# A change to a kernel

A Trainium2 kernel in raw Bass. Each change is traced through the code before it is run; then its result is given, and at the end why.

## The inputs

From the reference program:

~~~python
D_MODEL = 1024
BATCH = 1
SEQ = 512
DEPTH = 1
N_META = 16
HEAD_DIM = 64
SB_HEADS = D_MODEL // (2 * HEAD_DIM)
RW_HEADS = D_MODEL // (2 * HEAD_DIM)
SB_WIDTH = SB_HEADS * HEAD_DIM
RW_WIDTH = RW_HEADS * HEAD_DIM
DECAY_LORA = 64
AAA_LORA = 64
GATE_LORA = 128
RW_SHIFT_WIDTH = 3 * RW_WIDTH + DECAY_LORA + AAA_LORA + GATE_LORA
P_IN = 3 * SB_WIDTH + RW_SHIFT_WIDTH + 2 * D_MODEL
D_FF = -(-8 * D_MODEL // (3 * 256)) * 256
Q_BLOCK = 128
RMS_EPS = 1e-6
GN_EPS = 64e-5
kernel_name = 'hybrid_stickbreak_rwkv7_block'
_drawn_inputs = setup_inputs
def setup_inputs(seed: int = 0) -> dict:
    key = jax.random.key(seed)
    ks = jax.random.split(key, 26)
    nrm = lambda k, shape, s: jax.random.normal(k, shape, jnp.float32) * s
    L = DEPTH
    return {
        'x': nrm(ks[0], (BATCH, SEQ, D_MODEL), 1.0),
        'meta_tokens': nrm(ks[1], (N_META, D_MODEL), 1.0),
        'norm_mix_pre': 1.0 + nrm(ks[2], (L, D_MODEL), 0.05),
        'norm_mix_post': 1.0 + nrm(ks[3], (L, D_MODEL), 0.05),
        'w_in': nrm(ks[4], (L, D_MODEL, P_IN), D_MODEL ** -0.5),
        'rw_shift_mu': jax.random.uniform(ks[5], (L, RW_SHIFT_WIDTH), jnp.float32),
        'rw_decay_up': nrm(ks[6], (L, DECAY_LORA, RW_WIDTH), 0.5 * DECAY_LORA ** -0.5),
        'rw_decay_base': jax.random.uniform(ks[7], (L, RW_WIDTH), jnp.float32, -6.0, -1.0),
        'rw_aaa_up': nrm(ks[8], (L, AAA_LORA, RW_WIDTH), AAA_LORA ** -0.5),
        'rw_aaa_base': nrm(ks[9], (L, RW_WIDTH), 0.1),
        'rw_gate_up': nrm(ks[10], (L, GATE_LORA, RW_WIDTH), GATE_LORA ** -0.5),
        'rw_k_k': 0.85 + nrm(ks[11], (L, RW_WIDTH), 0.1),
        'rw_k_a': 1.0 + nrm(ks[12], (L, RW_WIDTH), 0.1),
        'rw_r_k': nrm(ks[13], (L, RW_HEADS, HEAD_DIM), 0.1),
        'rw_ln_gain': 1.0 + nrm(ks[14], (L, RW_WIDTH), 0.05),
        'rw_ln_bias': nrm(ks[15], (L, RW_WIDTH), 0.02),
        'w_branch_sb': nrm(ks[16], (L, SB_WIDTH, D_MODEL), SB_WIDTH ** -0.5),
        'w_branch_rw': nrm(ks[17], (L, RW_WIDTH, D_MODEL), RW_WIDTH ** -0.5),
        'w_out': nrm(ks[18], (L, D_MODEL, D_MODEL), D_MODEL ** -0.5),
        'norm_ffn_pre': 1.0 + nrm(ks[19], (L, D_MODEL), 0.05),
        'norm_ffn_post': 1.0 + nrm(ks[20], (L, D_MODEL), 0.05),
        'w_ffn_gate': nrm(ks[21], (L, D_MODEL, D_FF), D_MODEL ** -0.5),
        'w_ffn_up': nrm(ks[22], (L, D_MODEL, D_FF), D_MODEL ** -0.5),
        'w_ffn_down': nrm(ks[23], (L, D_FF, D_MODEL), D_FF ** -0.5),
    }
def setup_inputs(seed=0):
    import zlib
    import numpy as np
    out = dict(_drawn_inputs(seed))
    spreads = {}
    factors = {'rw_decay_up': 5.002, 'rw_aaa_base': 2.815, 'rw_ln_bias': 5.548}
    for name, (base, spread) in spreads.items():
        noise = np.random.default_rng([zlib.crc32(name.encode()), seed]).standard_normal(out[name].shape)
        drawn = base * np.exp(spread * noise) if base else spread * noise
        out[name] = __import__('jax').numpy.asarray(drawn.astype(out[name].dtype))
    for name, factor in factors.items():
        out[name] = (out[name] * factor).astype(out[name].dtype)
    return out
~~~

## The kernel

This version passes the check below. Parts that the changes do not touch are left out, as marked.

~~~python
from contextlib import ExitStack
import concourse.bass as bass
from concourse import mybir
F32 = mybir.dt.float32
F32R = mybir.dt.float32r
U8 = mybir.dt.uint8
ALU = mybir.AluOpType
ACT = mybir.ActivationFunctionType
P = 128
D = 1024
SEQ = 512
META = 16
T = META + SEQ
HALF = T // 2
KT = D // P
HD = 64
PAIRS = 4
C = 64
PAD = C - META
NC_ = 1 + SEQ // C
TP = NC_ * C
LEVELS = 6
DFF = 2816
FT = DFF // P
QB = SEQ // P
RMS_EPS = 1e-6
GN_EPS = 64e-5
DEC = 0.6065306597126334
BIG_Z = 40.0
N_ZERO = 3
HIDDEN = -1e30
SQ, SK, SV, RR, RK, RV, XWA, XG, GSB, GRW = 0, 4, 8, 12, 16, 20, 24, 25, 26, 34
V_MU, V_DB, V_AB, V_KK, V_KA, V_RK, V_LG, V_LB = 0, 14, 18, 22, 26, 30, 34, 38
NVEC = 42
K_ID, K_TRI, K_CTRI, K_BLK, K_LT, K_LE, K_IST, K_RST = 0, 128, 256, 384, 512, 576, 640, 704
NK = K_RST + T
NB = LEVELS * C
RAW = 4
SPL = 2
BLOCKS = (4, 0, 1, 2, 3)
ORDER = [("xwa", XWA, 0), ("xg", XG, 0)]
# ... lines 42 to 44 left out
N_IN = len(ORDER)
AHEAD = 3
MERGE = []
# ... lines 48 to 52 left out
U_MIX = N_IN
U_OUT = U_MIX + 3 * KT
U_FFN = U_OUT + KT
U_DOWN = U_FFN + 2 * FT
N_UNITS = U_DOWN + FT
N_FFN_LOOP = 2 * FT // RAW
assert U_FFN % SPL == 0 and 2 * FT % RAW == 0 and RAW % SPL == 0
PREP_PE = ["decay", "aaa", "norm"]
PREP_ACT = ["sig", "ksq", "aaa", "inc", "inv", "exc", "rnorm"]
PREP_DVE = ["csum", "max", "recip", "kkn", "a", "bneg", "b", "k_a", "kmod", "rk"]
PREP_POOL = ["csum_x", "kk", "chunk", "r", "k"]
INV_ITEMS = {"A": (["A"], [], ["aab", "xt0", "arb"], ["ixt"]),
# ... lines 65 to 67 left out
SEQ_ITEMS = {"B": ([], [], [], ["bh"]),
# ... lines 69 to 71 left out
             "Z": (["Z"], ["z"], [], []),
             "SA": (["SA"], ["sa"], ["decay"], []),
             "S": (["OUT", "S"], ["out"], ["s"], [])}
ATT_ITEMS = {**{f"Q{_j}": ([f"Q{_j}"], [f"z{_j}"], [], [f"m{_j}"] if _j < 4 else []) for _j in range(5)},
             "M": ([], [], ["min1", "min0"], []),
             "E1": ([], ["exp1"], [], []), "E0": ([], ["exp0"], [], []),
             "L1": ([], ["ln1"], ["max1"], []), "L0": ([], ["ln0"], ["max0"], []),
             "H1": ([], [], ["hi1", "lo1"], []), "H0": ([], [], ["hi0", "lo0"], []),
             **{f"C{_j}": ([f"C{_j}"], [], [f"s{_j}"], []) for _j in range(5)},
             "V1": ([], ["w1"], [], []), "V0": ([], ["w0", "wm"], [], []),
             "O": (["O"], ["o"], [], [])}
ITEMS = {"inv": INV_ITEMS, "seq": SEQ_ITEMS, "att": ATT_ITEMS}
POST_ITEMS = {"mean": (["mean0", "mean1"], ["sq0", "sq1"], ["centre0", "centre1"], []),
              "var": (["var0", "var1"], ["root0", "root1"], ["recip0", "recip1"], []),
              "gate": (["gate0", "gate1"], ["gain0", "gain1"], ["norm0", "norm1"], ["bonus0", "bonus1"]),
              "out": ([], ["hi0", "hi1"], ["out0", "out1"], ["lo0", "lo1"])}
LATE = [("osb", 0), ("mean", 0), ("unit", 0), ("unit", 1), ("var", 0), ("mean", 1), ("unit", 2), ("gate", 0),
        ("out", 0), ("unit", 3), ("var", 1), ("unit", 4), ("gate", 1), ("out", 1), ("unit", 5)]
LATE += [("unit", i) for i in range(2 * AHEAD, len(MERGE))]
POST_PE, POST_ACT, POST_DVE, POST_POOL = (
    [("post", r, step) for item, r in LATE if item in POST_ITEMS for step in POST_ITEMS[item][e]] for e in range(4))
OUT_ORDER = (3, 0, 1, 2)
DOWN_ORDER = (2, 3, 0, 1)
HELD = 6
U_HELD = N_UNITS - HELD
def tail_steps(lists):
    return [f"{s}{t - i}" for t in range(QB + len(lists) - 1) for i, steps in enumerate(lists)
            if 0 <= t - i < QB for s in steps]
TAIL_1_ACT = ["sq0", "root0", "sq1", "root1", "sq_f0", "root_f0", "sq_f1", "root_f1",
              "sq2", "root2", "sq_f2", "root_f2", "sq3", "root3", "sq_f3", "root_f3"]
TAIL_1 = ["rec0", "z0", "res0", "rec1", "z1", "res1", "rec_f0", "xn0", "rec_f1", "xn1",
          "rec2", "z2", "res2", "rec_f2", "xn2", "rec3", "z3", "res3", "rec_f3", "xn3"]
TAIL_FFN = ["silu", "act", "hi", "lo"]
TAIL_2_ACT = tail_steps([["sq_a", "sq_b", "root"]])
TAIL_2 = tail_steps([["gain_a", "mean_a", "gain_b", "rec", "res_a", "res_b"]])
FFN_AT = len(TAIL_1)
LAST_AT = FFN_AT + FT * len(TAIL_FFN)
def after(steps, n, step):
    return n * len(steps) + steps.index(step) + 1
def mixing_order():
    heads = 2 * PAIRS
    att = [("att", 0, f"Q{j}") for j in range(5)]
    for h in range(heads):
# ... lines 115 to 142 left out
MIXING = mixing_order()
LAST_C = NC_ - 1
LEFT_OUT = [("seq", LAST_C, s) for s in ("T0", "T1", "S", "bh", "kh", "decay", "s")]
MIX_PE, MIX_ACT, MIX_DVE, MIX_POOL = (
    [(kind, n, step) for kind, n, item in MIXING for step in ITEMS[kind][item][e] if (kind, n, step) not in LEFT_OUT]
    for e in range(4))
def upto(steps, kind, n, step):
    return steps.index((kind, n, step)) + 1
def build(nc, x, meta, w_in, w_sb, w_rw, w_out, w_g, w_u, w_d, decay_up, aaa_up, gate_up,
          vecs, g_mix_pre, g_mix_post, g_ffn_pre, g_ffn_post, kf, kb, out):
    with ExitStack() as ctx:
        def sem(name):
            return ctx.enter_context(nc.semaphore(name))
# ... lines 156 to 158 left out
        def sb(name, shape, dt=F32):
            size = 1
            for n in shape[1:]:
                size *= n
            size *= 1 if dt == U8 else 4
            t = nc.alloc_sbuf_tensor_at(name, shape, dt, offset=cursor[0])
            cursor[0] += (size + 31) // 32 * 32
            assert cursor[0] <= end, (name, cursor[0], end)
            return t
# ... lines 168 to 183 left out
        h_hi = sb("h_hi", [P, KT, T], F32R)
        h_lo = sb("h_lo", [P, KT, T], F32R)
# ... lines 186 to 234 left out
        def st(name):
            return sb(name, [P, PAIRS, C])
# ... lines 237 to 243 left out
        NS = 1280 + SEQ
# ... lines 245 to 252 left out
        mg_hi = sb("merged_hi", [P, KT, SEQ], F32R)
        mg_lo = sb("merged_lo", [P, KT, SEQ], F32R)
# ... lines 255 to 267 left out
        def at(offset, name, shape, dt=F32):
            cursor[0] = offset
            return sb(name, shape, dt)
# ... lines 271 to 274 left out
        ztok = [at(ffn_at + n, f"z_tok{b}", [P, D]) for b, n in enumerate((20480, 53504, 57600, 78080))]
# ... lines 276 to 285 left out
        psum = ctx.enter_context(nc.psum_tensor("psum", [P, 8, 512], F32))
        def bank(b, n=512):
            return psum[:, b, 0:n]
        def both(b):
            return psum[:, b:b + 2, 0:HALF]
        def halves(ap):
            return ap.rearrange("p (a b) -> p a b", a=2)
        def quads(b, n):
            return psum[:, b, 0:PAIRS * n].rearrange("p (q n) -> p q n", q=PAIRS)
# ... lines 295 to 303 left out
        w_split = sem("w_split")
        w_used = sem("w_used")
# ... lines 306 to 310 left out
        n_hi = sem("norm_hi")
        n_lo = sem("norm_lo")
# ... lines 313 to 331 left out
        mrg_dve = sem("merge_dve")
# ... lines 333 to 337 left out
        tail_dve = sem("tail_dve")
        f_sig = sem("ffn_sig")
        stored = sem("stored")
        block = ctx.enter_context(nc.Block())
        def tile_of(w, f):
            return w[:, f * P:(f + 1) * P].rearrange("(k p) n -> p k n", p=P)
        def raw3(u, k=KT):
            return raw[u % RAW][:, 0:k * P].rearrange("p (k n) -> p k n", k=k)
        def load_unit(sp, u):
            if u >= RAW:
                sp.wait_ge(w_split, u - RAW + 1)
            if u < U_MIX:
                sp.dma_start(raw3(u), tile_of(w_in, ORDER[u][1])).then_inc(w_in_raw[u % RAW], 16)
            elif u < U_OUT:
                kind, j = MERGE[u - U_MIX]
                if kind == "branch":
                    half = KT // 2
                    sp.dma_start(raw3(u)[:, 0:half], tile_of(w_sb, j)).then_inc(w_in_raw[u % RAW], 16)
                    sp.dma_start(raw3(u)[:, half:KT], tile_of(w_rw, j)).then_inc(w_in_raw[u % RAW], 16)
                else:
                    f = (GSB if kind == "gate_sb" else GRW) + j
                    sp.dma_start(raw3(u), tile_of(w_in, f)).then_inc(w_in_raw[u % RAW], 16)
            elif u < U_FFN:
                k = u - U_OUT
                sp.dma_start(raw[u % RAW][:], w_out[k * P:(k + 1) * P, :]).then_inc(w_in_raw[u % RAW], 16)
            else:
                k = u - U_DOWN
                sp.dma_start(raw[u % RAW][:], w_d[k * P:(k + 1) * P, :]).then_inc(w_in_raw[u % RAW], 16)
        def split(u):
            if U_OUT + SPL <= u < U_FFN:
                return o_hi[u - U_OUT - SPL], o_lo[u - U_OUT - SPL]
            if U_HELD <= u < N_UNITS - SPL:
                return held_hi[u - U_HELD], held_lo[u - U_HELD]
            return w_hi[u % SPL], w_lo[u % SPL]
        def landed(u):
            n = sum(1 + (U_MIX <= v < U_OUT and MERGE[v - U_MIX][0] == "branch")
                    for v in range(u % RAW, u + 1, RAW))
            return 16 * n
        def hi_unit(act, u):
            act.wait_ge(w_in_raw[u % RAW], landed(u))
            if SPL <= u < U_OUT + SPL or U_FFN + SPL <= u < U_HELD:
                act.wait_ge(w_used, u - SPL + 1)
            elif U_FFN <= u < U_FFN + SPL:
                act.wait_ge(w_used, u - KT + 1)
            elif u >= N_UNITS - SPL:
                act.wait_ge(w_used, u - HELD + 1)
            nc.scalar.activation(split(u)[0][:], raw[u % RAW][:], ACT.Copy).then_inc(w_hi_done, 1)
        def lo_unit(dve, u):
            dve.wait_ge(w_hi_done, u + 1)
            hi, lo = split(u)
            nc.vector.tensor_sub(lo[:], raw[u % RAW][:], hi[:].bitcast(F32)).then_inc(w_split, 1)
        def products(u, w0, outs, xh, xl, kts, last=False):
            hi, lo = w_hi[u % SPL], w_lo[u % SPL]
            n = 0
            total = 3 * len(kts)
            for i, k in enumerate(kts):
                for w, xs in ((hi, xh), (hi, xl), (lo, xh)):
                    for o, (c0, c1) in outs:
                        mm = nc.tensor.matmul(o, w[:, (w0 + i) * P:(w0 + i + 1) * P], xs[:, k, c0:c1],
                                              start=(n == 0), stop=(n == total - 1))
                    n += 1
            return mm
        WIDTH = [SEQ - P * j for j in range(QB)] + [SEQ]
        OFF = [sum(WIDTH[:j]) for j in range(QB + 1)]
        KEYS = [(META + P * j, P) for j in range(QB)] + [(0, META)]
        PART = (slice(0, NS // 2), slice(NS // 2, NS))
        I0, I1 = (0, 2), (1, 3)
        S0, S1 = 4, 5
        CBANK, QBANK = 6, 7
        def cols(c):
            return slice(c * C, (c + 1) * C)
        def head(h):
            return slice(h * C, (h + 1) * C)
        def y_of(p):
            return ar[:, 0, p, C:TP]
        @block.sync
        def _(sp):
            sp.dma_start(xb[4][0:META, :], meta).then_inc(x_in[4], 16)
            sp.dma_start(xb[0][:], x[0:P, :]).then_inc(x_in[0], 16)
            sp.dma_start(g_row[:], g_mix_pre.to_broadcast([P, D])).then_inc(gain_in, 16)
            sp.dma_start(ident, kf[:, K_ID:K_ID + P]).then_inc(ident_in, 16)
            for b in range(1, QB):
                sp.dma_start(xb[b][:], x[b * P:(b + 1) * P, :]).then_inc(x_in[b], 16)
            load_unit(sp, 0)
            sp.dma_start(vrow[:], vecs).then_inc(vec_in, 16)
            load_unit(sp, 1)
            for dst, src in ((masks_f[:], kb), (consts[:, K_TRI:NK], kf[:, K_TRI:NK]), (lora[0:64, :], decay_up),
                             (lora[64:P, :], aaa_up), (gup[:], gate_up)):
                sp.dma_start(dst, src).then_inc(const_in, 16)
            for u in range(2, U_FFN):
                load_unit(sp, u)
                if u == U_FFN - 3:
                    sp.wait_ge(w_used, U_OUT)
                    sp.wait_ge(mrg_dve, 4 * KT)
                    for i, g in enumerate((g_mix_post, g_ffn_pre, g_ffn_post)):
                        sp.dma_start(grows[:, i, :], g.to_broadcast([P, D])).then_inc(rows_in, 16)
                    for b in OUT_ORDER:
                        sp.dma_start(resid[:, b, :], x[b * P:(b + 1) * P, :]).then_inc(resid_in, 16)
            with sp.Fori(0, N_FFN_LOOP) as i:
                for s in range(RAW):
                    sp.wait_ge(w_split, i * RAW + (U_FFN + s - RAW + 1))
                    f = i * (RAW // 2) + s // 2
                    w = (w_g, w_u)[s % 2]
                    sl = (U_FFN + s) % RAW
                    sp.dma_start(raw[sl][:, :].rearrange("p (k n) -> p k n", k=KT),
                                 w.rearrange("(k p) n -> p k n", p=P)[:, :, bass.ds(f * P, P)]
                                 ).then_inc(w_in_raw[sl], 16)
            for u in range(U_DOWN, N_UNITS):
                load_unit(sp, u)
            for n, b in enumerate(DOWN_ORDER):
                for h, part in enumerate("ab"):
                    sp.wait_ge(tail_dve, LAST_AT + TAIL_2.index(f"res_{part}{n}") + 1)
                    sp.dma_start(out[b * P:(b + 1) * P, 512 * h:512 * h + 512],
                                 resid[:, b, 512 * h:512 * h + 512]).then_inc(stored, 16)
            sp.wait_ge(stored, 32 * QB)
        @block.gpsimd
        def _(pool):
            g = nc.gpsimd
            def lo_beside(us):
                for u in us:
                    pool.wait_ge(w_hi_done, u + 1)
                    g.tensor_sub(w_lo[u % SPL][:], raw[u % RAW][:], w_hi[u % SPL][:].bitcast(F32)).then_inc(w_split, 1)
            lo_beside([0])
            pool.wait_ge(const_in, 16 * 5)
# ... lines 462 to 517 left out
            for item, r in LATE:
                for q in range(2):
# ... lines 520 to 524 left out
                    if item == "out":
                        pool.wait_ge(post_act, upto(POST_ACT, "post", r, f"hi{q}"))
                        g.tensor_sub(orw_lo[:, p, :], yo[q][:], orw_hi[:, p, :].bitcast(F32)).then_inc(post_pool, 1)
        def gate_no(i):
            kind, j = MERGE[i]
            return 2 * j + (kind == "gate_rw")
        def norm_cols(b):
            return (0, META) if b == 4 else (META + P * b, P)
        @block.scalar
        def _(act):
            s_ = nc.scalar
            def norm_hi(n, width, c0, b=None):
                b = n % 4 if b is None else b
                for h in range(2):
                    act.wait_ge(n_tp, n + h + 1)
                    s_.activation(h_hi[:, 4 * h:4 * h + 4, c0:c0 + width], quads(b + h, width),
                                  ACT.Copy).then_inc(n_hi, 1)
            def square(i):
                b = BLOCKS[i]
                n = META if b == 4 else P
                act.wait_ge(x_in[b], 16)
                s_.activation(xn[b][0:n, :], xb[b][0:n, :], ACT.Square,
                              accum_out=small[0:n, b:b + 1]).then_inc(n_sq, 1)
            def root(i):
                b = BLOCKS[i]
                act.wait_ge(n_dve, 2 * i + 3)
                s_.activation(small[:, 24 + b:25 + b], small[:, 16 + b:17 + b], ACT.Sqrt).then_inc(n_rs, 1)
# ... lines 552 to 673 left out
            for kind, i in LATE:
# ... lines 675 to 680 left out
                if kind == "mean":
                    for q in range(2):
                        act.wait_ge(post_dve, upto(POST_DVE, "post", i, f"centre{q}"))
                        if i:
                            act.wait_ge(post_pe, upto(POST_PE, "post", i - 1, f"var{q}"))
                        s_.activation(ysq[q][:], y_of(2 * i + q), ACT.Square).then_inc(post_act, 1)
                if kind == "var":
                    for q in range(2):
# ... lines 689 to 703 left out
                if kind == "unit":
                    u = U_MIX + i
                    what, j = MERGE[i]
                    act.wait_ge(w_used, u + 1)
                    if what == "branch":
                        hi_unit(act, u + 2)
                        act.wait_ge(mrg_dve, 4 * j + 3)
                        s_.activation(mg_hi[:, j, :], mrg_t[0][:], ACT.Copy).then_inc(mrg_hi, 1)
                    else:
                        n = gate_no(i)
                        if j >= AHEAD:
                            act.wait_ge(mrg_dve, 4 * (j - AHEAD) + 2)
                        s_.activation(sig_t[n % (2 * AHEAD)][:], bank(n % 2), ACT.Sigmoid).then_inc(gate_out, 1)
                        hi_unit(act, u + 2)
            for k in range(KT - 2):
                hi_unit(act, U_OUT + k + 2)
            def tail_root(block, count):
                act.wait_ge(tail_act, count)
                s_.activation(small[:, 16 + block:17 + block], small[:, block:block + 1], ACT.Sqrt,
                              bias=small[:, 6:7], scale=1.0 / D).then_inc(tail_act, 1)
            def tail_square(block, t, count):
                if t < QB - 1:
                    act.wait_ge(blocks_done, t + 1)
                else:
                    act.wait_ge(w_used, U_FFN)
                s_.activation(ztok[block][:], psum[:, 2 * block:2 * block + 2, :], ACT.Square,
                              accum_out=small[:, block:block + 1]).then_inc(tail_act, 1)
                tail_root(block, count)
            act.wait_ge(eps_ok, 1)
            def out_square(n):
                tail_square(OUT_ORDER[n], n, TAIL_1_ACT.index(f"sq{n}") + 1)
            def ffn_square(n):
                b = OUT_ORDER[n]
                act.wait_ge(tail_dve, TAIL_1.index(f"res{n}") + 1)
                s_.activation(ztok[b][:], resid[:, b, :], ACT.Square,
                              accum_out=small[:, b:b + 1]).then_inc(tail_act, 1)
                tail_root(b, TAIL_1_ACT.index(f"sq_f{n}") + 1)
            def out_hi(n):
                norm_hi(10 + 2 * n, P, P * OUT_ORDER[n], 2 * OUT_ORDER[n])
            out_square(0)
            out_square(1)
            ffn_square(0)
            ffn_square(1)
            out_square(2)
            out_hi(0)
            out_hi(1)
            ffn_square(2)
            hi_unit(act, U_FFN)
            hi_unit(act, U_FFN + 1)
            out_square(3)
            out_hi(2)
            ffn_square(3)
            out_hi(3)
            with act.Fori(0, N_FFN_LOOP) as i:
                for s in range(RAW):
                    u0 = U_FFN + s
                    act.wait_ge(w_used, i * RAW + (u0 + 1))
                    if s % 2 == 0:
                        t = s // 2
                        act.wait_ge(tail_dve, i * (2 * len(TAIL_FFN)) + (FFN_AT + (t - 2) * len(TAIL_FFN) + 1))
                        s_.activation(ffn_t[t][:], bank(2 * t), ACT.Sigmoid).then_inc(f_sig, 1)
                    v = u0 + 2
                    act.wait_ge(w_in_raw[v % RAW], i * 16 + landed(v))
# ... lines 767 to 769 left out
            for t, b in enumerate(DOWN_ORDER):
# ... lines 771 to 774 left out
                act.wait_ge(tail_act, len(TAIL_1_ACT) + TAIL_2_ACT.index(f"sq_b{t}") + 1)
                act.wait_ge(tail_dve, LAST_AT + TAIL_2.index(f"mean_a{t}") + 1)
                s_.activation(small[:, 16 + b:17 + b], small[:, 8 + b:9 + b], ACT.Sqrt,
                              bias=small[:, 12 + b:13 + b], scale=1.0 / D).then_inc(tail_act, 1)
        @block.vector
        def _(dve):
            v_ = nc.vector
            def norm_lo(n, width, c0, b=None):
                b = n % 4 if b is None else b
                for h in range(2):
                    dve.wait_ge(n_hi, n + h + 1)
                    v_.tensor_sub(h_lo[:, 4 * h:4 * h + 4, c0:c0 + width], quads(b + h, width),
                                  h_hi[:, 4 * h:4 * h + 4, c0:c0 + width].bitcast(F32)).then_inc(n_lo, 1)
            def mean(i):
                b = BLOCKS[i]
                dve.wait_ge(n_sq, i + 1)
                v_.tensor_scalar(small[:, 8 + b:9 + b], small[:, b:b + 1], 1.0 / D, RMS_EPS,
                                 ALU.mult, ALU.add).then_inc(n_dve, 1)
                dve.wait_ge(n_dve, 2 * i + 2)
                v_.reciprocal(small[:, 16 + b:17 + b], small[:, 8 + b:9 + b]).then_inc(n_dve, 1)
# ... lines 795 to 809 left out
            norm_lo(8, norm_cols(3)[1], norm_cols(3)[0])
            dve.wait_ge(w_split, 1)
            lo_unit(dve, 1)
            dve.wait_ge(vec_ok, 1)
# ... lines 814 to 818 left out
            for u, (kind, f, p) in enumerate(ORDER):
# ... lines 820 to 841 left out
                if q - 1 in range(PAIRS) and step == 0:
                    dve.wait_ge(bonus_pe, q)
                    m = HALF - META
                    v_.tensor_mul(bonus[:, q - 1, 0:m], psum[:, 6, META:HALF], vv[:, q - 1, C:C + m])
                    v_.tensor_mul(bonus[:, q - 1, m:SEQ], psum[:, 7, 0:HALF], vv[:, q - 1, C + m:TP]).then_inc(bonus_dve, 1)
                if q in range(PAIRS) and step == 1:
                    dve.wait_ge(prep_pe, after(PREP_PE, q, "norm"))
                    v_.tensor_scalar(halves(ksq[:]), both(4), 1e-24, None, ALU.max).then_inc(prep_dve, 1)
                    dve.wait_ge(prep_dve, after(PREP_DVE, q, "max"))
                    v_.reciprocal(rnorm[:], ksq[:]).then_inc(prep_dve, 1)
# ... lines 852 to 872 left out
            def pairs_of(ap):
                return ap.unsqueeze(1).to_broadcast([P, PAIRS, ap.shape[1]])
            for kind, n, s in MIXING:
# ... lines 876 to 916 left out
                if kind == "att" and s[0] == "H":
                    part = PART[int(s[1])]
                    dve.wait_ge(mix_dve, upto(MIX_DVE, "att", h, f"max{s[1]}"))
                    v_.tensor_copy(sp_hi[:, part], sp_[:, part]).then_inc(mix_dve, 1)
                    dve.wait_ge(mix_dve, upto(MIX_DVE, "att", h, f"hi{s[1]}"))
                    v_.tensor_sub(sp_lo[:, part], sp_[:, part], sp_hi[:, part].bitcast(F32)).then_inc(mix_dve, 1)
                if kind == "att" and s[0] == "C":
# ... lines 924 to 929 left out
            for kind, i in LATE:
                if kind == "mean":
                    for q in range(2):
                        dve.wait_ge(post_pe, upto(POST_PE, "post", i, f"mean{q}"))
                        y = y_of(2 * i + q)
                        v_.scalar_tensor_tensor(y, bank(4 + q), -1.0 / HD, y, ALU.mult, ALU.add).then_inc(post_dve, 1)
                if kind == "var":
                    for q in range(2):
# ... lines 938 to 944 left out
                if kind == "out":
                    for q in range(2):
                        dve.wait_ge(post_pool, upto(POST_POOL, "post", i, f"bonus{q}"))
                        dve.wait_ge(post_pe, upto(POST_PE, "post", i, f"gate{q}"))
                        if i:
                            dve.wait_ge(post_pool, upto(POST_POOL, "post", i - 1, f"lo{q}"))
                        v_.tensor_mul(yo[q][:], bank(2 + 2 * i + q), y_of(2 * i + q)).then_inc(post_dve, 1)
                if kind == "unit":
                    u = U_MIX + i
                    what, j = MERGE[i]
                    lo_unit(dve, u + 2)
                    if what == "branch":
                        n = 2 * j
                        dve.wait_ge(w_used, u + 1)
                        dve.wait_ge(gate_out, n + 2)
                        if j:
                            dve.wait_ge(mrg_dve, 4 * j)
                        b = 2 + 2 * (j % 2)
                        v_.tensor_mul(mrg_t[0][:], bank(b), sig_t[n % (2 * AHEAD)][:]).then_inc(mrg_dve, 1)
                        v_.tensor_mul(mrg_t[1][:], bank(b + 1), sig_t[(n + 1) % (2 * AHEAD)][:]).then_inc(mrg_dve, 1)
                        dve.wait_ge(mrg_dve, 4 * j + 2)
                        v_.tensor_add(mrg_t[0][:], mrg_t[0][:], mrg_t[1][:]).then_inc(mrg_dve, 1)
                        dve.wait_ge(mrg_hi, j + 1)
                        v_.tensor_sub(mg_lo[:, j, :], mrg_t[0][:], mg_hi[:, j, :].bitcast(F32)).then_inc(mrg_dve, 1)
            for k in range(KT - 2):
                lo_unit(dve, U_OUT + k + 2)
            def inverse(b, roots):
                dve.wait_ge(tail_act, roots)
                v_.reciprocal(small[:, 24 + b:25 + b], small[:, 16 + b:17 + b]).then_inc(tail_dve, 1)
            def normed(b, row, rec):
                dve.wait_ge(tail_dve, rec)
                v_.scalar_tensor_tensor(ztok[b][:].rearrange("p (a n) -> p a n", a=2), psum[:, 2 * b:2 * b + 2, :],
                                        small[:, 24 + b:25 + b], grows[:, row, :].rearrange("p (a n) -> p a n", a=2),
                                        ALU.mult, ALU.mult).then_inc(tail_dve, 1)
            def add_residual(b, z):
                dve.wait_ge(tail_dve, z)
                v_.tensor_add(resid[:, b, :], resid[:, b, :], ztok[b][:]).then_inc(tail_dve, 1)
            def out_norm(n):
                b = OUT_ORDER[n]
                inverse(b, TAIL_1_ACT.index(f"root{n}") + 1)
                normed(b, 0, TAIL_1.index(f"rec{n}") + 1)
                add_residual(b, TAIL_1.index(f"z{n}") + 1)
            def ffn_norm(n):
                b = OUT_ORDER[n]
                inverse(b, TAIL_1_ACT.index(f"root_f{n}") + 1)
                dve.wait_ge(tail_dve, TAIL_1.index(f"rec_f{n}") + 1)
                v_.scalar_tensor_tensor(ztok[b][:], resid[:, b, :], small[:, 24 + b:25 + b],
                                        grows[:, 1, :], ALU.mult, ALU.mult).then_inc(tail_dve, 1)
            def out_lo(n):
                norm_lo(10 + 2 * n, P, P * OUT_ORDER[n], 2 * OUT_ORDER[n])
            dve.wait_ge(rows_in, 48)
            dve.wait_ge(resid_in, 16 * QB)
            out_norm(0)
            out_norm(1)
            ffn_norm(0)
            ffn_norm(1)
            out_norm(2)
            out_lo(0)
            out_lo(1)
            ffn_norm(2)
            lo_unit(dve, U_FFN)
            lo_unit(dve, U_FFN + 1)
            out_norm(3)
            out_lo(2)
            ffn_norm(3)
            out_lo(3)
            with dve.Fori(0, N_FFN_LOOP) as i:
                per = 2 * len(TAIL_FFN)
                for s in range(RAW):
                    u0 = U_FFN + s
                    v = u0 + 2
                    dve.wait_ge(w_hi_done, i * RAW + (v + 1))
                    v_.tensor_sub(w_lo[v % SPL][:], raw[v % RAW][:], w_hi[v % SPL][:].bitcast(F32)).then_inc(w_split, 1)
                    if s % 2 == 1:
                        t = s // 2
                        at = FFN_AT + t * len(TAIL_FFN)
                        dve.wait_ge(f_sig, i * 2 + (t + 1))
                        v_.tensor_mul(ffn_t[t][:], bank(2 * t), ffn_t[t][:]).then_inc(tail_dve, 1)
                        dve.wait_ge(tail_dve, i * per + (at + 1))
                        v_.tensor_mul(ffn_u[t][:], bank(2 * t + 1), ffn_t[t][:]).then_inc(tail_dve, 1)
                        dve.wait_ge(tail_dve, i * per + (at + 2))
                        tile = i * 2 + t
                        v_.tensor_scalar(act_hi[:, bass.ds(tile, 1), :], ffn_u[t][:].unsqueeze(1), 1.0, None,
                                         ALU.mult).then_inc(tail_dve, 1)
                        dve.wait_ge(tail_dve, i * per + (at + 3))
                        v_.tensor_tensor(act_lo[:, bass.ds(tile, 1), :], ffn_u[t][:].unsqueeze(1),
                                         act_hi[:, bass.ds(tile, 1), :].bitcast(F32),
                                         ALU.subtract).then_inc(tail_dve, 1)
            for k in range(2, FT):
                lo_unit(dve, U_DOWN + k)
            for t, b in enumerate(DOWN_ORDER):
                for h, part in enumerate("ab"):
                    c = slice(512 * h, 512 * h + 512)
                    dve.wait_ge(tail_act, len(TAIL_1_ACT) + TAIL_2_ACT.index(f"sq_{part}{t}") + 1)
                    v_.tensor_mul(ztok2[b][:, c], psum[:, 2 * b + h, :], grows[:, 2, c]).then_inc(tail_dve, 1)
                    if h == 0:
                        v_.tensor_scalar(small[:, 12 + b:13 + b], small[:, b:b + 1], 1.0 / D, RMS_EPS,
                                         ALU.mult, ALU.add).then_inc(tail_dve, 1)
                inverse(b, len(TAIL_1_ACT) + TAIL_2_ACT.index(f"root{t}") + 1)
                dve.wait_ge(tail_dve, LAST_AT + TAIL_2.index(f"rec{t}") + 1)
                for h in range(2):
                    c = slice(512 * h, 512 * h + 512)
                    v_.scalar_tensor_tensor(resid[:, b, c], ztok2[b][:, c], small[:, 24 + b:25 + b], resid[:, b, c],
                                            ALU.mult, ALU.add).then_inc(tail_dve, 1)
        @block.tensor
        def _(pe):
            t_ = nc.tensor
            def norm_transpose(n, src, width, b=None):
                for h in range(2):
                    if b is None and n >= 4:
                        pe.wait_ge(n_lo, n + h - 3)
                    for k in range(4):
                        f = (4 * h + k) * P
                        mm = t_.transpose(quads((n % 4 if b is None else b) + h, width)[:, k, :], src[0:width, f:f + P],
                                          ident[0:width, 0:width])
                    mm.then_inc(n_tp, 1)
            pe.wait_ge(ident_in, 16)
            for i, b in enumerate(BLOCKS):
                pe.wait_ge(n_x, i + 1)
                norm_transpose(2 * i, xn[b][:, :], META if b == 4 else P)
            pe.wait_ge(vec_in, 16)
            t_.transpose(psum[:, 7, 0:NVEC], vrow[:], ident[0:NVEC, 0:NVEC]).then_inc(vec_tp, 1)
            pe.wait_ge(n_lo, 10)
            pe.wait_ge(vec_ok, 1)
            for u, (kind, f, p) in enumerate(ORDER):
                pe.wait_ge(w_split, u + 1)
                if u >= 2:
                    pe.wait_ge(in_out, u - 1)
# ... lines 1073 to 1075 left out
                else:
                    outs = [(bank(b, HALF), (0, HALF)), (bank(b + 1, HALF), (HALF, T))]
                products(u, 0, outs, h_hi, h_lo, range(KT)).then_inc(w_used, 1)
                q, step = divmod(u - 5, 4)
                hv = ((0, HALF), (HALF, T))
                if u == 2:
                    pe.wait_ge(const_in, 16 * 5)
                if q in range(PAIRS) and step == 0:
# ... lines 1084 to 1086 left out
                    for i, (c0, c1) in enumerate(hv):
                        mm = t_.matmul(bank(4 + i, HALF), lora[0:64, q * P:q * P + P], twx[0:64, c0:c1], start=True, stop=True)
                    mm.then_inc(prep_pe, 1)
                if q - 1 in range(PAIRS) and step == 0:
                    pe.wait_ge(prep_dve, after(PREP_DVE, q - 1, "rk"))
                    for i, (c0, c1) in enumerate(hv):
                        mm = t_.matmul(bank(6 + i, HALF), blk, rkp[:, c0:c1], start=True, stop=True)
                    mm.then_inc(bonus_pe, 1)
                if q in range(PAIRS) and step == 1:
                    if q:
# ... lines 1097 to 1121 left out
            def heads(outs, terms):
                for p in range(PAIRS):
                    for i, (w, m) in enumerate(terms):
                        for hd in (head(0), head(1)):
                            mm = t_.matmul(outs[hd, p, :], w(hd, p), m(hd, p), start=(i == 0), stop=(i == len(terms) - 1))
                return mm
            def whole(t):
                return lambda hd, p: t[hd, p, :]
            def identity(hd, p):
                return st_id[hd, :]
            LAST = LEVELS - 1
            pe.wait_ge(tri_ok, 1)
            for kind, n, s in MIXING:
# ... lines 1135 to 1174 left out
                if kind == "seq" and s == "Z":
# ... lines 1176 to 1178 left out
                    a_c = lambda hd, p: ar[hd, 0, p, cols(c)]
                    heads(quads(S0, C), [(a_c, whole(s_st)), (whole(aak), whole(v_tm))][0 if c else 1:]).then_inc(mix_pe, 1)
                if kind == "seq" and s == "SA":
                    pe.wait_ge(mix_act, upto(MIX_ACT, "seq", c, "z"))
                    pe.wait_ge(mix_dve, upto(MIX_DVE, "inv", c, f"xt{LAST}"))
                    heads(quads(S1, C), [(whole(xt[c % 3]), whole(z_st))]).then_inc(mix_pe, 1)
                    if c == LAST_C:
                        products(U_MIX, 0, [(bank(0), (META, T))], h_hi, h_lo, range(KT)).then_inc(w_used, 1)
                if kind == "seq" and s == "S":
                    pe.wait_ge(mix_act, upto(MIX_ACT, "seq", c, "sa"))
                    r_c = lambda hd, p: ar[hd, 1, p, cols(c)]
                    heads(quads(S0, C), [(whole(s_st), r_c), (whole(v_tm), whole(ark)),
                                         (whole(sa_st), whole(arb[c % 3]))][0 if c else 1:]).then_inc(mix_pe, 1)
                    if c == LAST_C:
                        continue
                    heads(quads(S1, C), [(whole(bh), whole(sa_st)), (whole(kh), whole(v_tm))]).then_inc(mix_pe, 1)
                if kind == "att":
# ... lines 1196 to 1208 left out
                    if s[0] == "C":
# ... lines 1210 to 1220 left out
                        for part in (sp_hi, sp_lo):
                            mm = t_.matmul(psum[0:kn, CBANK, SEQ - WIDTH[j]:SEQ], tri_r[0:kn, 0:kn],
                                           part[0:kn, OFF[j]:OFF[j] + WIDTH[j]], start=(j == 3 and part is sp_hi),
                                           stop=(j == 4 and part is sp_lo), skip_group_check=True)
                        mm.then_inc(mix_pe, 1)
                    if s == "O":
                        ps = psum[rows, QBANK, :]
# ... lines 1228 to 1231 left out
                        for j in range(QB):
                            mm = t_.matmul(ps[:, SEQ - WIDTH[j]:SEQ], vtok[:, j, vc], z_h[:, OFF[j]:OFF[j] + WIDTH[j]],
                                           start=False, stop=(j == QB - 1))
                        mm.then_inc(mix_pe, 1)
            for kind, i in LATE:
                if kind == "osb":
                    pe.wait_ge(mix_act, len(MIX_ACT))
                    pe.wait_ge(mix_dve, len(MIX_DVE))
                if kind == "mean":
                    for q in range(2):
                        if i:
                            pe.wait_ge(post_dve, upto(POST_DVE, "post", i - 1, f"centre{q}"))
                        t_.matmul(bank(4 + q), blk, y_of(2 * i + q), start=True, stop=True).then_inc(post_pe, 1)
                if kind == "var":
                    for q in range(2):
                        pe.wait_ge(post_act, upto(POST_ACT, "post", i, f"sq{q}"))
                        if i:
                            pe.wait_ge(post_act, upto(POST_ACT, "post", i - 1, f"root{q}"))
                        t_.matmul(bank(6 + q), blk, ysq[q][:], start=True, stop=True).then_inc(post_pe, 1)
                if kind == "gate":
                    for q in range(2):
                        if i:
                            pe.wait_ge(post_dve, upto(POST_DVE, "post", i, f"centre{q}"))
                        f0 = (2 * i + q) * P
                        t_.matmul(bank(2 + 2 * i + q), gup[:, f0:f0 + P], sg[:, META:T], start=True, stop=True).then_inc(post_pe, 1)
                if kind == "unit":
                    u = U_MIX + i
                    what, j = MERGE[i]
                    if i == 0:
                        continue
                    pe.wait_ge(w_split, u + 1)
                    if what == "branch":
                        if j == 0:
                            pe.wait_ge(osb_l, 1)
                        if j >= 2:
                            pe.wait_ge(mrg_dve, 4 * (j - 2) + 2)
                        b = 2 + 2 * (j % 2)
                        products(u, 0, [(bank(b), (0, SEQ))], osb_hi, osb_lo, range(PAIRS))
                        if j == 0:
                            pe.wait_ge(post_dve, len(POST_DVE))
                            pe.wait_ge(post_pool, len(POST_POOL))
                        products(u, PAIRS, [(bank(b + 1), (0, SEQ))], orw_hi, orw_lo, range(PAIRS)).then_inc(w_used, 1)
                    else:
                        n = gate_no(i)
                        if n >= 2:
                            pe.wait_ge(gate_out, n - 1)
                        products(u, 0, [(bank(n % 2), (META, T))], h_hi, h_lo, range(KT)).then_inc(w_used, 1)
            def block_products(u, k, b, hi, lo, hs, n):
                wh, wl = split(u)
                for i, (xs, w) in enumerate(((hi, wh), (hi, wl), (lo, wh))):
                    for h in hs:
                        mm = t_.matmul(bank(2 * b + h), xs[:, k, P * b:P * b + P], w[:, 512 * h:512 * h + 512],
                                       start=(k == 0 and i == 0), stop=(k == n - 1 and i == 2))
                return mm
            def activated(k, b):
                if k == 0 and b == 2:
                    pe.wait_ge(tail_dve, FFN_AT + (FT - 2) * len(TAIL_FFN))
                if k == 0 and b == 0:
                    pe.wait_ge(tail_dve, LAST_AT)
            pe.wait_ge(gate_out, 2 * KT)
            def out_block(k, b):
                return block_products(U_OUT + k, k, b, mg_hi, mg_lo, range(2), KT)
            def out_transpose(n):
                pe.wait_ge(tail_dve, TAIL_1.index(f"xn{n}") + 1)
                norm_transpose(10 + 2 * n, ztok[OUT_ORDER[n]][:, :], P, 2 * OUT_ORDER[n])
            for k in range(KT):
                pe.wait_ge(w_split, U_OUT + k + 1)
                pe.wait_ge(mrg_dve, 4 * (k + 1))
                for b in OUT_ORDER[:2]:
                    mm = out_block(k, b)
                    if k == KT - 1:
                        mm.then_inc(blocks_done, 1)
            for k in range(KT):
                mm = out_block(k, OUT_ORDER[2])
            mm.then_inc(blocks_done, 1)
            out_transpose(0)
            out_transpose(1)
            for k in range(KT):
                out_block(k, OUT_ORDER[3]).then_inc(w_used, 1)
            out_transpose(2)
            out_transpose(3)
            pe.wait_ge(n_lo, 18)
            with pe.Fori(0, N_FFN_LOOP) as i:
                per = 2 * len(TAIL_FFN)
                for s in range(RAW):
                    u = U_FFN + s
                    t = s // 2
                    pe.wait_ge(w_split, i * RAW + (u + 1))
                    step = 1 + s % 2
                    pe.wait_ge(tail_dve, i * per + (FFN_AT + (t - 2) * len(TAIL_FFN) + step))
                    products(u, 0, [(bank(s), (0, SEQ))], h_hi, h_lo, range(KT)).then_inc(w_used, 1)
            early, late = DOWN_ORDER[:2], DOWN_ORDER[2:]
            turns = [(k, b) for bs in (early, late) for k in range(2) for b in bs] + \
                    [(k, b) for k in range(2, FT - HELD) for b in DOWN_ORDER]
            for k, b in turns:
                if b == DOWN_ORDER[0]:
                    pe.wait_ge(w_split, U_DOWN + k + 1)
                activated(k, b)
                mm = block_products(U_DOWN + k, k, b, act_hi, act_lo, range(2), FT)
                if b == DOWN_ORDER[-1]:
                    mm.then_inc(w_used, 1)
            for b in DOWN_ORDER:
                for h in range(2):
                    for k in range(FT - HELD, FT):
                        if b == DOWN_ORDER[0] and h == 0:
                            pe.wait_ge(w_split, U_DOWN + k + 1)
                        mm = block_products(U_DOWN + k, k, b, act_hi, act_lo, (h,), FT)
                    mm.then_inc(blocks_done, 1)
def tables():
    import numpy as np
    i = np.arange(P)
    row, col = i[:, None], i[None, :]
# ... lines 1344 to 1357 left out
def kernel(**inputs):
# ... lines 1359 to 1374 left out
    args = [nc.dram_tensor(f"in_{n}", v.shape, mybir.dt.from_np(v.dtype), kind="ExternalInput").ap()
            for n, v in arrays.items()]
    out = nc.dram_tensor("out", (SEQ, D), F32, kind="ExternalOutput").ap()
# ... lines 1378 to 1381 left out
~~~

## The check

Each version is built for the chip and then run in the instruction-level simulator with its race detector on. The run must end, and the outputs must be finite and agree with the reference within bounds. A version can fail by a data race, a semaphore race, a deadlock, NaN or inf, wrong values, a read of memory that it has not written, or a refusal by the build. The simulator fills memory that was never written with NaN and refuses most reads of bytes that still belong to an earlier tile. The race detector takes semaphore waits and drains, with what follows from them, as order. Queue order serves between TensorE's matmuls and transposes, except in the row-tile case below; on another engine it does not order a compute instruction's write after an earlier compute instruction's read, whatever the distance. It also counts as data races, when nothing orders them, two engines on one PSUM bank and 32-partition quadrant, reads included; two matmuls from different row tiles of one tiling mode into one bank and quadrant; and two Pool instructions in which different Q7 cores both read or both write the same 16 partitions, the cores being counted from each operand's start partition. A wait on an engine's compute instruction covers its earlier compute instructions. Most reads of SBUF or PSUM bytes last written under another tensor's name are refused, padding included.

## Change 1, to the kernel above

~~~diff
--- before.py
+++ after.py
@@ -90,7 +90,8 @@
 LATE += [("unit", i) for i in range(2 * AHEAD, len(MERGE))]
 POST_PE, POST_ACT, POST_DVE, POST_POOL = (
     [("post", r, step) for item, r in LATE if item in POST_ITEMS for step in POST_ITEMS[item][e]] for e in range(4))
-OUT_ORDER = (3, 0, 1, 2)
+OUT_ORDER = (0, 1, 2, 3)
+FIRST = 3 * P
 DOWN_ORDER = (2, 3, 0, 1)
 HELD = 6
 U_HELD = N_UNITS - HELD
@@ -426,7 +427,7 @@
                 sp.dma_start(dst, src).then_inc(const_in, 16)
             for u in range(2, U_FFN):
                 load_unit(sp, u)
-                if u == U_FFN - 3:
+                if u == U_FFN - 1:
                     sp.wait_ge(w_used, U_OUT)
                     sp.wait_ge(mrg_dve, 4 * KT)
                     for i, g in enumerate((g_mix_post, g_ffn_pre, g_ffn_post)):
@@ -1309,17 +1310,27 @@
             for k in range(KT):
                 out_block(k, OUT_ORDER[3]).then_inc(w_used, 1)
             out_transpose(2)
+            pe.wait_ge(n_lo, 16)
+            for s in range(2):
+                pe.wait_ge(w_split, U_FFN + s + 1)
+                products(U_FFN + s, 0, [(bank(s, FIRST), (0, FIRST))], h_hi, h_lo, range(KT))
             out_transpose(3)
             pe.wait_ge(n_lo, 18)
-            with pe.Fori(0, N_FFN_LOOP) as i:
+            for s in range(2):
+                products(U_FFN + s, 0, [(psum[:, s, FIRST:SEQ], (FIRST, SEQ))], h_hi, h_lo, range(KT)).then_inc(w_used, 1)
+            def ffn_unit(i, s):
                 per = 2 * len(TAIL_FFN)
-                for s in range(RAW):
-                    u = U_FFN + s
-                    t = s // 2
-                    pe.wait_ge(w_split, i * RAW + (u + 1))
-                    step = 1 + s % 2
-                    pe.wait_ge(tail_dve, i * per + (FFN_AT + (t - 2) * len(TAIL_FFN) + step))
-                    products(u, 0, [(bank(s), (0, SEQ))], h_hi, h_lo, range(KT)).then_inc(w_used, 1)
+                ahead, t = s // RAW, s % RAW // 2
+                u = U_FFN + s
+                pe.wait_ge(w_split, i * RAW + (u + 1))
+                step = 1 + s % 2
+                pe.wait_ge(tail_dve, i * per + (FFN_AT + ahead * per + (t - 2) * len(TAIL_FFN) + step))
+                products(u, 0, [(bank(s % RAW), (0, SEQ))], h_hi, h_lo, range(KT)).then_inc(w_used, 1)
+            with pe.Fori(0, N_FFN_LOOP - 1) as i:
+                for s in range(2, RAW + 2):
+                    ffn_unit(i, s)
+            for s in range(2, RAW):
+                ffn_unit(N_FFN_LOOP - 1, s)
             early, late = DOWN_ORDER[:2], DOWN_ORDER[2:]
             turns = [(k, b) for bs in (early, late) for k in range(2) for b in bs] + \
                     [(k, b) for k in range(2, FT - HELD) for b in DOWN_ORDER]
~~~

### Trace

1. Hunks in order, effects only.
   - `OUT_ORDER` becomes (0, 1, 2, 3). This changes which resid, ztok, small columns and PSUM banks (2b, 2b+1) each turn of the out projection uses. New name `FIRST = 384`.
   - On the sync queue the gain rows and resid loads move from after `load_unit` of U_FFN-3 to after U_FFN-1. Semaphores rows_in and resid_in.
   - On PE, after `out_transpose(2)`, units U_FFN and U_FFN+1 run over columns 0:384 into banks 0 and 1. After `out_transpose(3)` they run over 384:512 and increment w_used. The loop rotates to s = 2..5 for ten trips, then s = 2, 3.

2. Banks of the first pair. Before, `OUT_ORDER[:2]` was (3, 0), so banks 6, 7, 0, 1. Now it is (0, 1), so banks 0, 1, 2, 3. The PE waits before them are `pe.wait_ge(gate_out, 2 * KT)` = 16, then per k `pe.wait_ge(w_split, U_OUT + k + 1)` and `pe.wait_ge(mrg_dve, 4 * (k + 1))`.
   Banks 0 and 1 last held the gate products, read by ScalarE's Sigmoid with `then_inc(gate_out, 1)`. Sixteen of those means all are read. Block 0 is closed by the gate_out wait.

3. Banks 2 and 3 for block 1. Who used them last? Branch j uses `b = 2 + 2 * (j % 2)`: j = 6 has banks 2, 3 and j = 7 has banks 4, 5. DVE reads them in `tensor_mul(mrg_t[0][:], bank(b), ...)` and the next one, which bring mrg_dve to 4j+1 and 4j+2. For j = 6 these are 25 and 26.
   What does PE know of them when it issues `out_block(0, 1)`? Its mrg_dve waits so far are, for branch j = 7, 4*(7-2)+2 = 22, and for k = 0, 4. Neither reaches 26.

4. Does `w_split >= U_OUT + 1` help? That count comes from `lo_unit(dve, u + 2)` with u + 2 = U_OUT, which is i = 22, since U_OUT = U_MIX + 24. In the DVE loop `lo_unit` stands before the branch's multiplies in the same unit.
   The lines that fill MERGE are left out. The printed ones narrow it: 24 units, gates AHEAD = 3 pairs in front, `sig_t` indexed modulo 6, and a gate of j waiting on `4 * (j - AHEAD) + 2`, so the natural sequence is six gates, then branch j followed by the gates of j+3. The end is then branch 5, 6, 7 at i = 21, 22, 23. So w_split reaches U_OUT+1 immediately before the j = 6 multiplies, not after them.

5. Could ScalarE bring an order? PE waits on gate_out 16, whose last Sigmoid waited for mrg_dve 4*(7-3)+2 = 18. `hi_unit(act, U_OUT)` at i = 22 follows ScalarE's i = 21 copy, which waited 4*5+3 = 23. Both are below 25. No path carries the multiplies 25 and 26 to PE.
   At k = 1, w_split U_OUT+2 comes from `lo_unit` at i = 23, behind those multiplies on DVE, so only k = 0 is open. There `out_block(0, 1)` writes bank 2 with start=True, then bank 3, while VectorE may still read `bank(2)` and `bank(3)` of branch 6. A start matmul also overwrites the branch product, so this is both a write over unread data and a bank conflict. The Trainium skill's PSUM page says the hardware does not arbitrate a TensorE write against a VectorE read in one bank and quadrant.

6. Did the old order have this? Block 3's banks 6, 7 were last read in the post stage, and PE's branch j = 0 waits `len(POST_DVE)`; ScalarE's var roots feed those DVE steps. Block 1 came third, after k = 7's mrg_dve wait of 32. So the old order was closed and the new one removes exactly that cover for banks 2, 3. Block 2 (banks 4, 5) is still third, after mrg_dve 32.

7. Moved loads. After `load_unit(U_FFN-1)` sync waits w_used U_OUT and mrg_dve 32, then loads. DVE waits `rows_in, 48` and `resid_in, 64` after its lo_units, and the PE out blocks up to the third need neither. `load_unit(U_FFN-1)` needs w_split U_FFN-4, given by DVE's `lo_unit` loop. No cycle. The gains and resid are loaded under the same names.

8. Early FFN part. `pe.wait_ge(n_lo, 16)`: out_lo(n) brings n_lo to 12 + 2n, so 16 covers turns 0, 1, 2, which are now blocks 0, 1, 2, columns 0:384 of h_hi and h_lo. The new order makes that contiguous. Banks 0, 1 were last read by norm_lo of turn 0. Closed by the same wait.
   Deadlock? out_lo(2) needs out_hi(2), hence out_transpose(2), already issued, and out_norm(3), which needs w_used U_FFN, already given. w_split U_FFN+2 comes from `lo_unit` before `out_norm(3)`; its ScalarE part waits on w_used U_OUT+2 at most. No cycle.

9. Second part. Columns 384:512 of banks 0, 1 start with start=True. That clears the has_written bits of the whole bank, but columns 0:384 are finished and their data stay. Values hold. w_used rises once per unit, so ScalarE cannot overwrite w_hi[0] before both parts have read it.

10. Rotated loop. For s = 4: ahead = 1, t = 0, bank 0, w_split i*4+U_FFN+5, tail wait i*8+FFN_AT+8-8+1, equal to the old trip i+1, s = 0. First trip s = 2: FFN_AT-3, already true. Middle i = 5, s = 5: unit U_FFN+25, bank 1, FFN_AT+42, as the old i = 6, s = 1. Last: i = 9 ends at U_FFN+41, then U_FFN+42 and 43 at i = 10. That is 44 units, equal to 2*FT. Weight slots follow u % 2, with RAW even. Closed.

11. Weighing. The ztok and resid overlays are partly left out and are not judged. Rotation, counts and the split products hold. The open access is the k = 0 write of block 1 into banks 2, 3 beside DVE's branch 6 reads, ordered by no semaphore under the derived MERGE order. The race detector goes by order, so it would report this whatever the timing. The forecast is a data race, with the unseen MERGE filling as the main doubt.

Verdict before the run: it fails with a data race (chance of passing: 12 in 100).

### Result

The version failed with a data race.

~~~text
PsumBankConflict: PSUM bank conflict (core 0): PE WRITE(psum) and the earlier DVE READ(psum) both use PSUM bank 2, partitions 0-31, and nothing orders them: the earlier instruction is DVE instruction #416 and engine PE is only synchronized with DVE instructions through #415.
Prior Instruction I-2751 : DVE TensorTensor wait:S[merge_dve]>=24 out=[dt.float32@merge_t0_155_set:[[512, 128], [1, 512]]] in=[dt.float32@psum_set+1024:[[4096, 128], [1, 512]], dt.float32@sig_t0_149_set:[[512, 128], [1, 512]]] op=AluOpType.mult  update:S[merge_dve]++1
Current Instruction I-7528 :  PE Matmult out=[dt.float32@psum_set+1024:[[4096, 128], [1, 512]]] in=[dt.float32r@w_hi0_53_set:[[1024, 128], [1, 512]], dt.float32r@merged_hi_147_set+128:[[4096, 128], [1, 128]]] start_tensor_calc=True stop_tensor_calc=False tile_size=(128, 128) tile_position=(0, 0) 
~~~

## Trying a fix

Steps 3 to 5 found this: the Matmult at psum_set+1024 is block 1's bank 2, and the DVE read waiting merge_dve>=24 is branch 6's first multiply, #416 against PE's #415. PE needs count 26 before block 1, covering bank 3 too; block 0 needs no wait.

~~~diff
--- before.py
+++ after.py
@@ -1300,4 +1300,6 @@
                 pe.wait_ge(mrg_dve, 4 * (k + 1))
                 for b in OUT_ORDER[:2]:
+                    if k == 0 and b == OUT_ORDER[1]:
+                        pe.wait_ge(mrg_dve, 4 * (KT - 2) + 2)
                     mm = out_block(k, b)
                     if k == KT - 1:
~~~

Count 26 is reached when both multiplies of branch 6 have finished, so banks 2 and 3 are free before block 1 starts. PE has by then issued every merge unit, so DVE needs nothing later from PE and no cycle arises. Blocks 2 and 3 stay behind count 32. The remaining risk is a second fault hidden by the first, in the ztok and resid overlays, whose layout is partly left out, or in the split products. Chance of passing: 85 in 100.

The patched version passed the check.

The run confirms that the added wait closes the race on bank 2 and that no further fault the check can see was behind it; the patched version was not run on a chip. The try's "PE's #415" misleads: the message says "synchronized with DVE instructions through #415", so #415 is a VectorE instruction, the last one that PE is ordered behind.

The patch cures the fault. It gives up the overlap of block 1's first products with branch 6's two multiplies. Raising the k = 0 wait in `pe.wait_ge(mrg_dve, 4 * (k + 1))` would also serve, but would hold block 0 too.

## Why change 1 failed

The deciding rule is in the check and in the Trainium skill's PSUM page: two engines on one bank and quadrant need an order, reads included. Before the change, the block's third place behind the last k's merge wait supplied it; waits that are met by instructions before that read do not. A chip neither arbitrates nor stalls there, so an overlap could corrupt data; whether timing would produce one is not run.

The trace in hindsight. The forecast of a data race was right. Step 5 decided it, with the counts of steps 3 and 4. Step 4 inferred the `MERGE` order, whose filling lines are left out, from the printed ones; the message supports its tail.

Step 6 is false in "Block 2 (banks 4, 5) is still third": under (3, 0, 1, 2) it was fourth, and it became third with the change. Its cover by `mrg_dve` 32 holds all the same.

The pass of the patched version shows, for the simulator, no fault in the moved loads, the split FFN products and the rotated loop, which it keeps. It also settles the overlays that step 11 left unjudged.

To carry over. When a change reorders output blocks whose PSUM banks follow from the block number, list for each block the last access of another engine to its banks and check that TensorE is ordered behind it, by a wait that counts that access or an instruction that is ordered after it, such as a later compute instruction on the same engine. A wait satisfied by the instruction just before the reader does not cover it.
